# A change to a kernel

A Trainium2 kernel in Tile. Each change is traced through the code before it is run; then its result is given, and at the end why.

## The inputs

From the reference program:

~~~python
D_MODEL = 1024
BATCH = 1
SEQ = 512
DEPTH = 2
DEC_BATCH = 8
DEC_SEQ = 8
PAST_LEN = 4096
PAGE_SIZE = 128
GLA_H = 4
GLA_DK = 32
GLA_DV = 64
GLA_WIDTH = GLA_H * GLA_DV
GLA_GATE_RANK = 16
GLA_GATE_TEMP = 16.0
GLA_CHUNK = 16
RET_H = 4
RET_DK = 64
RET_DV = 64
RET_WIDTH = RET_H * RET_DV
RET_CHUNK = 64
ROPE_BASE = 10000.0
SSD_H = 8
SSD_P = 64
SSD_WIDTH = SSD_H * SSD_P
SSD_G = 2
SSD_N = 64
SSD_CONV_W = 4
SSD_CONV_DIM = SSD_WIDTH + 2 * SSD_G * SSD_N
SSD_CHUNK = 64
D_MIX = GLA_WIDTH + RET_WIDTH + SSD_WIDTH
MOE_GROUPS = 4
MOE_PER_GROUP = 4
MOE_EXPERTS = MOE_GROUPS * MOE_PER_GROUP
MOE_TOPK = 2
MOE_FF = 256
ALPHA = (2 * DEPTH) ** 0.25
BETA = (8 * DEPTH) ** -0.25
EPS = 1e-5
IN_WIDTHS = (GLA_H * GLA_DK, GLA_H * GLA_DK, GLA_WIDTH, GLA_GATE_RANK, GLA_WIDTH,
             RET_H * RET_DK, RET_H * RET_DK, RET_WIDTH, RET_WIDTH,
             SSD_WIDTH, SSD_CONV_DIM, SSD_H)
N_IN = sum(IN_WIDTHS)
kernel_name = 'hymba_gla_ret_ssd_hmoe_step'
~~~

The reference program's inputs, by name, type and shape:

~~~text
x_prompt: float32 [1, 512, 1024]
x_sample: float32 [8, 8, 1024]
c_prompt: float32 [1, 1024]
c_sample: float32 [8, 1024]
state_gla: float32 [2, 8, 4, 32, 64]
state_ret: float32 [2, 8, 4, 64, 64]
state_ssd: float32 [2, 8, 8, 64, 64]
state_conv: float32 [2, 8, 3, 768]
w_ada: float32 [2, 1024, 6144]
b_ada: float32 [2, 6144]
w_in: float32 [2, 1024, 3096]
gla_w_gate: float32 [2, 16, 128]
gla_b_gate: float32 [2, 128]
gla_norm: float32 [2, 256]
ret_norm: float32 [2, 256]
ssd_conv_w: float32 [2, 4, 768]
ssd_conv_b: float32 [2, 768]
ssd_dt_bias: float32 [2, 8]
ssd_a_log: float32 [2, 8]
ssd_d: float32 [2, 8]
ssd_norm: float32 [2, 512]
w_out: float32 [2, 1024, 1024]
ln1_g: float32 [2, 1024]
ln1_b: float32 [2, 1024]
moe_w_group: float32 [2, 1024, 4]
moe_b_group: float32 [2, 4]
moe_w_expert: float32 [2, 1024, 16]
moe_b_expert: float32 [2, 16]
moe_w1: float32 [2, 16, 1024, 256]
moe_w3: float32 [2, 16, 1024, 256]
moe_w2: float32 [2, 16, 256, 1024]
ln2_g: float32 [2, 1024]
ln2_b: float32 [2, 1024]
~~~

## The kernel

This version passes the check below. Parts that the changes do not touch are left out, as marked.

~~~python
import math
from contextlib import ExitStack, nullcontext
import numpy as np
import concourse.bass as bass
import concourse.tile as tile
from concourse import mybir
F32 = mybir.dt.float32
F32R = mybir.dt.float32r
I32 = mybir.dt.int32
AF = mybir.ActivationFunctionType
ALU = mybir.AluOpType
AX = mybir.AxisListType
PSUM = bass.MemoryType.PSUM
DRAM = bass.MemoryType.DRAM
L = 2
D = 1024
# ... lines 17 to 19 left out
T = 576
NT = 5
NB = 8
ALPHA = (2 * L) ** 0.25
EPS = 1e-5
NE = 16
NX = 4
NBLK = 3 * NE + NX
# ... lines 28 to 32 left out
def _tables():
# ... lines 34 to 47 left out
    for half in (64, 32, 16, 8):
# ... lines 49 to 51 left out
        lev.append(np.where(right, (j > ref) & (j <= i), (j > i) & (j <= ref)))
# ... lines 53 to 83 left out
    offs, n = {}, 0
    for k, v in cols.items():
        offs[k] = (n, v.shape[1])
        n += v.shape[1]
    const = np.concatenate(list(cols.values()), 1)
    half = 32
    inv = (10000.0 ** (-np.arange(half) / half)).astype(np.float32)
    pos = np.zeros((5, 128), np.float32)
    step = np.zeros((5, 128))
    for t in range(4):
        pos[t] = np.arange(128) + 128 * t
        step[t] = np.arange(128)
    pos[4, :64] = 4096 + np.arange(64) % 8
    step[4, :64] = np.arange(64) % 8
    ang = (pos[:, :, None] * inv[None, None, :]).astype(np.float32).astype(np.float64)
    sc = np.zeros((5, 128, 8))
    for h in range(4):
        sc[:, :, h] = gam[h] ** (step + 1)
        sc[:, :, 4 + h] = gam[h] ** (-(step + 1)) * 0.125
    cs = np.cos(ang)[:, :, None, :] * sc[:, :, :, None]
    sn = np.sin(ang)[:, :, None, :] * sc[:, :, :, None]
    rope = np.stack([cs, sn], 0).transpose(2, 0, 1, 3, 4).astype(np.float32)
    return const, offs, np.ascontiguousarray(rope)
_CONST, _OFFS, _ROPE = _tables()
def build(nc, tc, a, dbg=None):
    with ExitStack() as ctx:
        _body(nc, tc, a, ctx, dbg)
def _body(nc, tc, a, ctx, dbg):
    pe, dve, act, pool, sp = nc.tensor, nc.vector, nc.scalar, nc.gpsimd, nc.sync
    def mkpool(stack, name, bufs=1, **kw):
        if kw.get("space") is None:
            kw["reuse_waits"] = "tile"
        return stack.enter_context(tc.tile_pool(name=name, bufs=bufs, **kw))
    cpool = mkpool(ctx, "const")
    psp = mkpool(ctx, "ps", 5, space=PSUM)
    psx = mkpool(ctx, "psx", 2, space=PSUM)
    pap = mkpool(ctx, "pa", 1, space=PSUM)
    wraw = mkpool(ctx, "wraw", 3)
    wsp = mkpool(ctx, "wsp", 2)
    lp = mkpool(ctx, "lay", 1)
    dp = mkpool(ctx, "dram", 1, space=DRAM)
    turns, held = [0], []
    def ps(cols=512, pl=None):
        if pl is None:
            turns[0] += 1
            pl = psx if turns[0] % 7 > 4 and not held else psp
        return pl.tile([128, cols], F32, name="ps", tag="ps")
    def dump(name, ap):
        if dbg is not None and name in dbg:
            sp.dma_start(a["dbg_" + name], ap)
    nres = _OFFS["iota384"][0]
    cst = cpool.tile([128, nres], F32, name="cst")
    sp.dma_start(cst, a["consts"][:, 0:nres])
    def C(name, shape=None):
        o, n = _OFFS[name]
        v = cst[:, o:o + n]
        if shape:
            v = v.rearrange(shape[0], **shape[1])
# ... lines 142 to 148 stand in the diff
    with ExitStack() as st:
        cp = mkpool(st, "cond")
        cT = cp.tile([128, KD, 9], F32, name="cT")
# ... lines 152 to 157 stand in the diff
    modT = {}
    feat = {}
    mod = {}
    def ada_group(l, g):
        for _ in ada_steps(l, g):
            pass
    def ada_steps(l, g):
        c0, turn = ((0, 0), (2048, 2), (4096, 0))[g]
        acc = pap.tile([128, 512], F32, name="ada", tag="ada")
        brow = lp.tile([128, 512], F32, name="brow", tag="brow", bufs=1)
        for q in range(4):
            o = c0 + 512 * ((q + turn) % 4)
            src = a["b_ada"][l:l + 1, o:o + 512]
            sp.dma_start(brow[32 * q:32 * q + 32], bass.AP(tensor=src.tensor, offset=src.offset, ap=[[0, 32], [1, 512]]))
        for k in range(KD):
            w = wraw.tile([128, 2048], F32, name="wada", tag="raw")
            sp.dma_start(w, a["w_ada"][l, 128 * k:128 * (k + 1), c0:c0 + 2048])
            for q in range(4):
                o = 512 * ((q + turn) % 4)
                pe.matmul(acc[32 * q:32 * q + 32, :], sc_[:, k, :], w[:, o:o + 512], start=(k == 0), stop=(k == KD - 1))
            yield
        s = lp.tile([128, 512], F32, name="adas", tag="adas", bufs=2)
        dve.tensor_tensor(s, acc, brow, op=ALU.add)
        mod[l, g] = s
        if g > 0:
            sp.dma_start(mrow[l][64 * g - 64:64 * g], s[64:128])
        if g == 2:
            lnq = wraw.tile([128, 2048], F32, name="lnq", tag="raw")[0:64, 0:1024].rearrange("p (i n) -> p i n", i=2)
            for i in range(2):
                for q in range(2):
                    src = a["ln"][l, i:i + 1, 512 * q:512 * (q + 1)]
                    sp.dma_start(lnq[32 * q:32 * q + 32, i], bass.AP(tensor=src.tensor, offset=src.offset, ap=[[0, 32], [1, 512]]))
            for i in range(2):
                dve.scalar_tensor_tensor(lnq[:, i], s[0:64], 1.0, lnq[:, i], op0=ALU.add, op1=ALU.mult)
            dve.tensor_tensor(lnq[:, 1], lnq[:, 1], mod[l, 1][0:64], op=ALU.add)
            for i in range(2):
                sp.dma_start(mrow[l][128 + 64 * i:192 + 64 * i], lnq[:, i])
            ab = lp.tile([128, 2, KD], F32, name="ab", tag="ab", bufs=1)
            p = ps()
            for i in range(2):
                for j in range(4):
                    c = 64 * (4 * i + j)
                    pe.transpose(p[:, c:c + 64], lnq[:, i, 128 * j:128 * (j + 1)], ident[0:64, 0:64])
            dve.tensor_copy(ab.rearrange("p i (q j) -> p i j q", j=4), p.rearrange("p (i j q r) -> p i j q r", i=2, j=4, q=2)[..., 0])
            feat[l] = ab
        if g == 0:
            m = lp.tile([128, KD, 2, 9], F32, name="modT", tag="modT", bufs=2)
            modT[l] = m
            p = ps()
            for j in range(4):
                pe.transpose(p[:, 128 * j:128 * (j + 1)], s[:, 128 * j:128 * (j + 1)], ident)
            pv = p.rearrange("p (j q b) -> p q j b", j=4, q=4)
            mv = m.rearrange("p (q j) s b -> p s q j b", j=4)
            for h in range(2):
                act.activation(mv[:, 0, h], pv[:, h, :, 0:9], AF.Copy)
                dve.tensor_scalar(mv[:, 1, h], pv[:, 2 + h, :, 0:9], 1.0, None, op0=ALU.add)
    def load_mod_rows(dst, l, i, r, at=None):
        m = mrow[l]
        at = r if at is None else at
        for h in range(2):
# ... lines 218 to 220 left out
            sp.dma_start(dst[:64 if r else 128, at, 512 * h:512 * (h + 1)],
                         bass.AP(tensor=src.tensor, offset=src.offset, ap=[[rs, 8], [0, 8], [1, 512]] if r else [[0, 128], [1, 512]]))
    def load_row(dst, src):
        sp.dma_start(dst, bass.AP(tensor=src.tensor, offset=src.offset, ap=[[0, 128], [1, src.shape[-1]]]))
# ... lines 225 to 238 left out
    def rsqrt(dst, src, tp, n, scale=1.0):
# ... lines 240 to 245 left out
        yi = y.bitcast(I32)
        dve.tensor_scalar(yi, v.bitcast(I32), 1, None, op0=ALU.logical_shift_right)
# ... lines 248 to 252 left out
    def rsqrt1(dst, src, tp, scale=1.0):
# ... lines 254 to 256 left out
        yi = y.bitcast(I32)
        dve.tensor_scalar(yi, v.bitcast(I32), 1, None, op0=ALU.logical_shift_right)
# ... lines 259 to 262 left out
    def bc(ap, axis, n):
        return ap.unsqueeze(axis).to_broadcast(list(ap.shape[:axis]) + [n] + list(ap.shape[axis:]))
    def tsl(t):
        return slice(128 * t, min(128 * (t + 1), T))
# ... lines 267 to 291 left out
    class Stream:
# ... lines 293 to 295 left out
        def ahead(self):
            if not self.next:
                return
            if self.after and len(self.next) > 8:
                after, self.after = self.after, None
                with tc.issue_after(after.ins):
# ... lines 302 to 314 left out
            self.ready.append(w)
# ... lines 316 to 366 left out
    def decays(l, S, hT, mp, z):
# ... lines 368 to 370 left out
        gadt = zp_.tile([40, T], F32, name="gadt")
# ... lines 372 to 377 left out
        rows = mp.tile([128, 24], F32, name="rows")
        load_row(rows, a["ssd_rows"][l:l + 1, :])
# ... lines 380 to 398 left out
        with ExitStack() as st:
            tp = mkpool(st, "gat", side="right")
# ... lines 401 to 423 left out
            act.activation(rows[:, 8:16], rows[:, 8:16], AF.Exp)
            dve.tensor_scalar(rows[:, 8:16], rows[:, 8:16], -1.0, None, op0=ALU.mult)
            dve.tensor_tensor(las, dt, bc(rows[:, 8:16], 1, NT), op=ALU.mult)
# ... lines 427 to 429 left out
        return la, lac, dt, las, rows
    def conv(l, S, hT, sp_):
        sc = ExitStack()
        cp_ = mkpool(sc, "conv", side="right")
        cv = sp_.tile([128, 5, T], F32, name="cv")
        bz = sp_.tile([128, 2, T], F32, name="bz")
# ... lines 436 to 442 left out
        for pc in range(3):
            wh, wl = S.take()
            for m in range(2):
# ... lines 446 to 459 left out
                acc = cp_.tile([128, T], F32, name="cacc", tag="cacc", bufs=2)
                av = acc[:, NP:T].rearrange("p (b t) -> p b t", b=8)
# ... lines 462 to 466 left out
                tt = cp_.tile([128, T], F32, name="ctanh", tag="ctanh", bufs=1)
# ... lines 468 to 478 left out
    def ssd(l, sp_, mp, norms, cv, bz, rows, dt, las, gates):
# ... lines 480 to 505 left out
        S = sp_.tile([128, 4, 64], F32, name="S")
# ... lines 507 to 510 left out
        for t in ORDER:
# ... lines 512 to 522 left out
            dve.tensor_tensor(y[:n], pxv[:n], bc(rows[:n, 16:24], 2, 64), op=ALU.mult)
# ... lines 524 to 551 left out
            if t > 0:
# ... lines 553 to 555 left out
                else:
                    cm = sp_.tile([128, 2, 8, 64], F32, name="cm")
                    pool.memset(cm, 0.0)
                    for g in range(2):
                        r = slice(64 * g, 64 * g + 64)
                        base = cm[r, g].rearrange("p b i -> p (b i)")[:, 0:1]
                        diag = bass.AP(tensor=base.tensor, offset=base.offset, ap=[list(base.ap[0]), [72, 8], [1, 8]])
# ... lines 563 to 624 left out
        norms.append(norm)
    def gla_in(S, hT, gp):
        q = gp.tile([128, T], F32, name="q")
        k = gp.tile([128, T], F32, name="k")
# ... lines 629 to 641 left out
    def gla(l, gp, q, k, v, la, lac, gates):
        sub = ExitStack()
        qx = gp.tile([128, 4, T], F32, name="qx")
# ... lines 645 to 780 left out
        diag = bass.AP(tensor=base.tensor, offset=base.offset, ap=[list(qm.ap[0]), [72, 8], [1, 8]])
# ... lines 782 to 815 left out
        dve.tensor_reduce(ms, sqt.rearrange("p t (h d) -> p (t h) d", h=4), axis=AX.X, op=ALU.add)
# ... lines 817 to 831 left out
    def ret(l, rp, qk, v, gates):
        def norm(t, n, o):
            ov = o[:n].rearrange("p (h d) -> p h d", h=4)
            st = rp.tile([128, 4, 6], F32, name="rst", tag="rst", bufs=2)
            mv = rp.tile([128, 4, 2], F32, name="rmv", tag="rmv", bufs=2)
            rs = rp.tile([128, 4], F32, name="rrs", tag="rrs", bufs=2)
            for h in range(4):
                dve.bn_stats(st[:n, h], ov[:, h])
                dve.bn_aggr(mv[:n, h], st[:n, h])
# ... lines 841 to 844 left out
        S = rp.tile([128, 2, 128], F32, name="S")
# ... lines 846 to 848 left out
        for i, t in enumerate(ORDER):
# ... lines 850 to 905 left out
            for hp in range(2):
                qm = rp.tile([128, 2, 8, 64], F32, name="qm", tag="qm", bufs=1)
                pool.memset(qm, 0.0)
                for h2 in range(2):
                    rr = slice(64 * h2, 64 * h2 + 64)
                    base = qm[rr, h2].rearrange("p b i -> p (b i)")[:, 0:1]
                    diag = bass.AP(tensor=base.tensor, offset=base.offset, ap=[list(base.ap[0]), [72, 8], [1, 8]])
# ... lines 913 to 942 left out
    def choose(t, lg, tp, R):
# ... lines 944 to 950 left out
        def first_max(tmp, x, m, iota):
            dve.scalar_tensor_tensor(tmp, x, m, iota[:n], op0=ALU.is_ge, op1=ALU.mult)
            dve.tensor_reduce(mm, tmp, axis=AX.X, op=ALU.max)
        dve.tensor_reduce(gm, gl, axis=AX.X, op=ALU.max)
# ... lines 955 to 957 left out
        dve.tensor_reduce(m1, em, axis=AX.X, op=ALU.max)
# ... lines 959 to 961 left out
        dve.tensor_reduce(m2, em, axis=AX.X, op=ALU.max)
# ... lines 963 to 1001 left out
    def counts(tp, R, tabs):
# ... lines 1003 to 1009 left out
        dve.tensor_copy(tabs[3][:, NX:NX + 3], b)
# ... lines 1011 to 1017 left out
    def left_over(R, raw, tabs):
# ... lines 1019 to 1023 left out
            return v.rearrange("p (a b) -> p a b", a=shape[0]) if len(shape) == 2 else v
        iota = tl(256)
        sp.dma_start(iota, a["consts"][:, nres + 128:nres + 384])
        p = psx.tile([128, 64], F32, name="ps", tag="ps")
        r, A = tl(NT, 2), tl(4, 16).rearrange("p (i a) e -> p i a e", i=2)
        S = [tl(256) for _ in range(2)]
        for t in ORDER:
            n = tp_(t)
            for i in range(2):
                dve.tensor_scalar(r[:n, t, i:i + 1], R["rk"][:n, t, i:i + 1], -256.0, None, op0=ALU.add)
                dve.tensor_scalar(S[i][:n], iota[:n], r[:n, t, i:i + 1], None, op0=ALU.is_equal)
            numbers(R, t, A[:n])
            place(A, S, range(2), t, p, t == ORDER[0], t == ORDER[-1])
        pc = psx.tile([128, 64], F32, name="ps", tag="ps")[:, 0:16]
        for u in ORDER:
            n = tp_(u)
            for i in range(2):
                pe.matmul(pc, ones[:n], R["oh"][:n, u, i], start=(u == ORDER[0] and i == 0), stop=(u == ORDER[-1] and i == 1))
        has = tl(2, 16)
        for b in range(2):
            dve.tensor_scalar(has[:, b], pc, 384.0 + 128 * b, None, op0=ALU.is_gt)
        xa, xb = tl(48), tl(48)
        dve.memset(xa[:, 0:16], 0.0)
        dve.memset(xb[:, 0:16], 0.0)
        dve.tensor_copy(xa[:, 16:48], has.rearrange("p b e -> p (b e)"))
        src, dst = xa, xb
        for d in (1, 2, 4, 8, 16):
            dve.tensor_tensor(dst[:, 16:48], src[:, 16:48], src[:, 16 - d:48 - d], op=ALU.add)
            src, dst = dst, src
        num = src[:, 16:48].rearrange("p (b e) -> p b e", b=2)
        pv = p.rearrange("p (b a e) -> p b a e", b=2, a=2)
        sel, jk, ds, es = tl(2, 16), tl(2, 16), tl(NX), tl(NX)[0:1]
        for j in range(NX):
            dve.scalar_tensor_tensor(sel, num, j + 1.0, has, op0=ALU.is_equal, op1=ALU.mult)
            dve.scalar_tensor_tensor(jk, pv[:, :, 0], 1.0, sel, op0=ALU.mult, op1=ALU.mult, accum_out=ds[:, j:j + 1])
            dve.scalar_tensor_tensor(jk, pv[:, :, 1], 1.0, sel, op0=ALU.mult, op1=ALU.mult, accum_out=tabs[2][:, 3 * NE + j:3 * NE + j + 1])
            dve.scalar_tensor_tensor(jk[0:1], sel[0:1], 1.0, bc(C("iota16")[0:1], 1, 2), op0=ALU.mult, op1=ALU.mult, accum_out=es[:, j:j + 1])
        c = slice(3 * NE, 3 * NE + NX)
        dve.tensor_scalar(tabs[1][:, c], ds, 4095.0, None, op0=ALU.add)
        dve.tensor_scalar(tabs[0][:, c], tabs[1][:, c], 1023, None, op0=ALU.bitwise_and)
        dve.tensor_scalar(es, es, -1.0, 16.0, op0=ALU.mult, op1=ALU.add)
        dve.tensor_scalar(tabs[3][:, 0:NX], es, NE - 1.0, None, op0=ALU.min)
    def expert_piece(l, e, i, w):
        nm = ("moe_w1", "moe_w3", "moe_w2")[i]
        src = a[nm][l, e] if isinstance(e, int) else a[nm][l, bass.ds(e, 1)].rearrange("o a b -> (o a) b")
        nk = 2 if i == 2 else KD
        sp.dma_start(w.rearrange("p (k n) -> p k n", k=nk), src.rearrange("(p k) n -> p k n", p=128))
    def expert_w(l, e, out):
        for i, w in enumerate(out):
            expert_piece(l, e, i, w)
        return list(out)
    class Ahead:
        def __init__(self, l):
            self.l, self.raw, self.z = l, [], []
        def load(self):
            self.raw = [load_w(a["w_in"][self.l, :, c:c + 256], 256) for c in (C_SZ, C_SZ + 256)]
        def split(self):
# ... lines 1081 to 1086 stand in the diff
            self.got = pool.indirect_dma_start(out=self.X, out_offset=None, in_=hbuf[:, :],
                                    in_offset=bass.IndirectOffsetOnAxis(ap=self.tabs[0][:, self.col:self.col + 1], axis=0),
                                    bounds_check=T - 1, oob_is_err=False)
        def split(self, i):
            self.w[i] = split(self.w[i], dst=self.hi())
        def turn(self):
            for h in range(2):
                p = ps(pl=self.pl)
                for k in range(4):
                    c = 512 * h + 128 * k
                    pe.transpose(p[:, 128 * k:128 * (k + 1)], self.X[:, c:c + 128], ident)
                pv = p.rearrange("p (k n) -> p k n", k=4)
                r = slice(4 * h, 4 * h + 4)
                act.activation(self.xh[:, r], pv, AF.Copy)
                dve.tensor_tensor(self.xl[:, r], pv, self.xh[:, r].bitcast(F32), op=ALU.subtract)
        def up(self, i):
            vh, vl = [w.rearrange("p (k n) -> p k n", k=KD) for w in self.w[i]]
            p = ps(256, self.pl)
            for k in range(KD):
                pe.matmul(p, self.xh[:, k], vh[:, k], start=(k == 0), stop=False)
                pe.matmul(p, self.xh[:, k], vl[:, k], start=False, stop=False)
                pe.matmul(p, self.xl[:, k], vh[:, k], start=False, stop=(k == KD - 1))
            if i == 0:
                act.activation(self.sl, p, AF.Silu)
            else:
                dve.tensor_tensor(self.slp.rearrange("p f a -> p a f"), self.sl.rearrange("p (a f) -> p a f", f=2),
                                  p.rearrange("p (a f) -> p a f", f=2), op=ALU.mult)
        def hid(self):
            p = ps(256, self.pl)
            for f in range(2):
                pe.transpose(p[:, 128 * f:128 * (f + 1)], self.slp[:, f], ident)
            pv = p.rearrange("p (f n) -> p f n", f=2)
            act.activation(self.hh, pv, AF.Copy)
# ... lines 1120 to 1126 stand in the diff
                p = ps(pl=self.pl)
                for f in range(2):
                    pe.matmul(p, hh[:, f], vh[:, f, c], start=(f == 0), stop=False)
                    pe.matmul(p, hh[:, f], vl[:, f, c], start=False, stop=False)
                    pe.matmul(p, hl[:, f], vh[:, f, c], start=False, stop=(f == 1))
                if h == 0:
                    act.activation(ys[:, c], p, AF.Copy, scale=wt[:, b:b + 1])
# ... lines 1134 to 1144 stand in the diff
            for _ in range(n):
                next(fill, None)
        for _ in fill:
            pass
    def chain(*gens):
        for g in gens:
            yield from g
    def phase_a(l, S, hT, gates, sL, z):
        ada, norms = ada_steps(0, 1) if l == 0 else iter(()), []
        with ExitStack() as st:
            mp = mkpool(st, "mix", side="right")
            la, lac, dt, las, rows = decays(l, S, hT, mp, z)
            gq = mkpool(st, "gq", side="right")
            (q, k, v), steps = gla_in(S, hT, gq)
            with ExitStack() as st2:
                sp_ = mkpool(st2, "ssd", side="right")
                cv, bz = conv(l, S, hT, sp_)
                sp_ = mkpool(st2, "ssdt", side="right")
                fill = chain(steps, tok_piece(S, hT, to_gate(gates[0])), ada)
                next(fill)
                next(fill)
                weave(ssd(l, sp_, mp, norms, cv, bz, rows, dt, las, gates), fill)
            (rqk, rv), steps = ret_in(S, hT, mkpool(sL, "retin"))
            with ExitStack() as st2:
                gp = mkpool(st2, "gla", side="right")
                fill = chain(steps, tok_piece(S, hT, to_gate(gates[1])))
                mixer = gla(l, gp, q, k, v, la, lac, gates)
                next(fill)
                next(mixer)
                next(fill)
                norms.pop()()
                weave(mixer, fill)
        return rqk, rv
    def phase_b(l, gates, nrm, gst, rqk, rv, x, R, tabs, rst, fill):
        if l == 0:
            sp.dma_start(x[0:64, 4, :], a["xs"])
            sp.dma_start(x[:, 0:4, :], a["xp"].rearrange("(t p) d -> p t d", p=128))
        else:
            sp.dma_start(x[0:64, 4, :], xdr[NP:T])
            for t in range(4):
                sp.dma_start(x[:, t, :], xdr[tsl(t)])
        rp = mkpool(rst, "rows1")
        g1 = rp.tile([128, 2, D], F32, name="g1")
        load_mod_rows(g1, l, 0, 0)
        load_mod_rows(g1, l, 0, 1)
        wr = rp.tile([128, KD, 20], F32, name="wr")
        sp.dma_start(wr, a["wr"][l, 0])
        br = rp.tile([128, 20], F32, name="br")
        load_row(br, a["br"][l:l + 1, :])
        tp = mkpool(rst, "tB")
        R["O"], R["Os"], R["A"] = rp.tile([128, NT, 16], F32, name="O"), rp.tile([128, 16], F32, name="Os"), rp.tile([128, NT, 2, 2, 16], F32, name="A")
        R["iota"] = rp.tile([128, 384], F32, name="iota")
        sp.dma_start(R["iota"], a["consts"][:, nres:nres + 384])
        wm = rp.tile([128, KD, 2, 20], F32, name="wm")
        sp.dma_start(wm[:, :, 0], a["wr"][l, 1])
        wsum = rp.tile([128, 2, 20], F32, name="wsum")
        mp = mkpool(gst, "mT", side="right")
# ... lines 1202 to 1239 left out
        rows = {}
        sums = rp.tile([128, NT, 2], F32, name="sums")
        def load_rows(r):
            for i in (2, 3):
                w = rp.tile([128, D], F32, name=f"r{i}", tag=f"r{i}", bufs=1)
                load_mod_rows(w.unsqueeze(1), l, i, r, 0)
                rows[r, i] = w
# ... lines 1247 to 1249 left out
        def stat(t):
# ... lines 1251 to 1256 left out
            if t != ORDER[-1]:
                dve.tensor_scalar(mu, sums[:n, t, 0:1], sums[:n, t, 1:2], -1.0 / D, op0=ALU.add, op1=ALU.mult)
                act.activation(hps[t][:n].rearrange("p k n -> p (k n)"), x[:n, t], AF.Square, bias=mu, accum_out=var)
                rsqrt1(rstd, var, tp, 1.0 / D)
            else:
                st = tp.tile([128, 2, 6], F32, name="bnst")
                mv = tp.tile([128, 2], F32, name="bnmv")
                for h in range(2):
                    dve.bn_stats(st[:n, h, :], x[:n, t, 512 * h:512 * (h + 1)])
                dve.bn_aggr(mv[:n], st[:n].rearrange("p a b -> p (a b)"))
# ... lines 1267 to 1270 left out
        def experts_in(t):
# ... lines 1272 to 1275 left out
            ra, rb = [rows[r, i][:n].rearrange("q (p k) -> q p k", k=KD) for i in (2, 3)]
# ... lines 1277 to 1320 left out
        def ranked(t):
            i = ORDER.index(t)
            A, S = R["A"][:tp_(t), t], hots[2 * i:2 * i + 2]
# ... lines 1324 to 1330 left out
            counts(tp, R, tabs)
# ... lines 1332 to 1336 left out
        def taken(blocks):
            j = slice(blocks[0], blocks[-1] + 1)
            pv = pt[:, 0:96].rearrange("p (j a e) -> p j a e", j=3, a=2)
            srci, dsti = [i[:, 0:3 * NE].rearrange("p (j e) -> p j e", j=3)[:, j] for i in tabs[0:2]]
            dve.tensor_scalar(dsti, pv[:, j, 0], 4095.0, None, op0=ALU.add)
            last.append(dve.tensor_scalar(srci, dsti, 1023, None, op0=ALU.bitwise_and))
        heads = ret(l, rtp, rqk, rv, gates)
        done = set()
        def advance(k, until=None):
            while k > 0 or (until is not None and until not in done):
                u = next(heads, NT)
                if u is not None:
                    done.add(u)
                if NT in done:
# ... lines 1351 to 1354 left out
        for i, t in enumerate(ORDER):
# ... lines 1356 to 1361 left out
            for _ in range(3):
# ... lines 1363 to 1374 left out
        held.append(pt)
        turned = out_turn(ORDER[0], (0, 1))
        for i, t in enumerate(ORDER):
# ... lines 1378 to 1382 left out
            for _ in range(2):
# ... lines 1384 to 1405 left out
        act.activation(tabs[2][:, 0:3 * NE].rearrange("p (j e) -> p j e", j=3),
# ... lines 1407 to 1411 left out
    def experts(last, l, x, R, tabs, rows2, rqk, rv, ahead):
        rk = rqk.rearrange("p t h s d -> p (t h s d)")
        Xs = [rk[:, 0:D], rk[:, D:2 * D], rv.rearrange("p t d -> p (t d)")[:, 0:D]]
        sl = rk[:, 2 * D:2 * D + 256], rk[:, 2 * D + 256:2 * D + 512].rearrange("p (f a) -> p f a", f=2)
        def two():
            return rows2.tile([128, 2, D], F32, name="rows", tag="rows", bufs=1)
        ln1 = two()
        tail = []
        scat = []
        with ExitStack() as sE:
# ... lines 1422 to 1424 left out
            Xs.append(ep.tile([128, D], F32, name="X3"))
# ... lines 1426 to 1430 left out
            hids.append([h3[:, 0], h3[:, 1]])
            sl2 = rv.rearrange("p t d -> p (t d)")[:, D:D + 256], lp.tile([128, 2, 128], F32, name="slp2", tag="gtanh", bufs=2)
            yss = [ep.tile([128, D], F32, name=f"ys{i}") for i in range(2)]
# ... lines 1434 to 1444 left out
            def aside(b):
                if 2 <= b < 2 + NT:
                    n, xt = tp_(b - 2), x[:tp_(b - 2), b - 2]
                    with tc.issue_after(bl[b + 1].got.ins):
# ... lines 1449 to 1456 left out
                if b == NE - 2:
# ... lines 1458 to 1460 left out
                    tail.append(g2)
            bl = [Block(b, tabs, scat, Xs[b % 2], xs[b % 2], hids[b % 2], yss[b % 2], sl, hi, psp) for b in range(NE)]
            b2 = [Block(NE + b, tabs, scat, Xs[2 + b % 2], xs[b % 2], hids[2], yss[1 - b % 2], sl2, None, psx) for b in range(NE)]
            b3 = [Block(2 * NE + b, tabs, scat, Xs[2 + b % 2], xs[b % 2], hids[3], yss[b % 2], sl2, None, psx) for b in range(NE)]
# ... lines 1465 to 1473 left out
            nx, second, third = [nc.values_load(tabs[3][0:1, NX + i:NX + i + 1], min_val=0, max_val=m)
                                 for i, m in enumerate((NX, 2 ** NE - 1, 2 ** NE - 1))]
# ... lines 1476 to 1479 left out
            with tc.issue_after(last.ins):
# ... lines 1481 to 1507 left out
                    b2[b].w = b3[b].w = bl[b].w
                    with has(b):
                        b2[b].turn()
                        with has(b, third):
                            b3[b].gather()
                        b2[b].up(0)
                        b2[b].up(1)
                        b2[b].hid()
                        with has(b, third):
                            b3[b].turn()
                            b3[b].up(0)
                            b3[b].up(1)
                            b3[b].hid()
                if b + 2 < NE:
                    with has(b + 2):
                        b2[b + 2].gather()
                if b + 1 < NE:
                    bl[b + 1].turn()
                    if b + 2 < NE:
                        bl[b + 2].gather()
                    bl[b + 1].split(1)
                if b > 0:
                    bl[b - 1].down()
                    bl[b - 1].scatter()
                if b < NE:
                    bl[b].hid()
                aside(b)
            raw = rows2.tile([128, 2048], F32, name="wraw", tag="raw", bufs=1)
            his = [pair(w2p) for _ in range(2)]
            with ExitStack() as sI:
                for j in range(NX):
                    sI.enter_context(tc.If(nx > j))
                    if j == 0:
                        left_over(R, raw, tabs)
                    q = Block(3 * NE + j, tabs, scat, Xs[j % 2], xs[j % 2], hids[j % 2], yss[j % 2], sl,
                              iter([his[0], his[1], his[0]]).__next__, psx)
                    e = sp.value_load(tabs[3][0:1, j:j + 1], min_val=0, max_val=NE - 1)
                    q.w = [raw] * 3
                    q.gather()
                    for i in range(2):
                        expert_piece(l, e, i, raw)
                        q.split(i)
                    q.turn()
                    q.up(0)
                    q.up(1)
                    expert_piece(l, e, 2, raw)
                    q.split(2)
                    q.hid()
                    q.down()
                    q.scatter()
        return tail[0]
    def combine(l, x, g2, rqk, sG, then, mid=None):
        rp = mkpool(sG, "comb")
        done, chains, loads = [], [], []
        rk = rqk.rearrange("p t h s d -> p (t h s d)")
        bufs = [[rp.tile([128, D], F32, name=f"y{c}{i}") for c in "ab"] for i in range(2)] + [[rk[:, 0:D], rk[:, D:2 * D]]]
        def sums(t):
            n, r = tp_(t), int(t == 4)
# ... lines 1566 to 1574 stand in the diff
                dve.tensor_tensor(ya[:n], ya[:n], g2[:n, r], op=ALU.mult)
            st = rp.tile([128, 4], F32, name="cst", tag="cst", bufs=2)
            dve.scalar_tensor_tensor(xt, ya[:n], 1.0, xt, op0=ALU.mult, op1=ALU.add, accum_out=st[:n, 0:1])
            dve.tensor_scalar(st[:n, 1:2], st[:n, 0:1], -1.0 / D, None, op0=ALU.mult)
            act.activation(ya[:n], xt, AF.Square, bias=st[:n, 1:2], accum_out=st[:n, 2:3])
            return st, add
        def norm(t, st):
            n = tp_(t)
            xt = x[:n, t]
            rsqrt1(st[:n, 3:4], st[:n, 2:3], rp, 1.0 / D)
            if mid is None:
                chains.append(dve.tensor_scalar(st[:n, 0:1], st[:n, 1:2], st[:n, 3:4], None, op0=ALU.mult))
                act.activation(xt, xt, AF.Identity, scale=st[:n, 3:4], bias=st[:n, 0:1])
            else:
                chains.append(dve.scalar_tensor_tensor(xt, xt, st[:n, 1:2], mid[:n], op0=ALU.add, op1=ALU.mult))
                act.activation(xt, xt, AF.Copy, scale=st[:n, 3:4])
            return then(t)
        for t in ORDER:
            st, add = sums(t)
            done.append(norm(t, st))
            yield add, loads[-1]
    def feat_ab(l, tp):
        m = modT[l]
        if l == 0:
            return m[:, :, 1], m[:, :, 0]
        lnT = tp.tile([128, 2, KD], F32, name="lnT")
        sp.dma_start(lnT, a["lnT"][l - 1])
        A = tp.tile([128, KD, 9], F32, name="fA")
        B = tp.tile([128, KD, 9], F32, name="fB")
        dve.tensor_tensor(A, m[:, :, 1], bc(lnT[:, 0], 2, 9), op=ALU.mult)
        dve.tensor_tensor(B, m[:, :, 1], bc(lnT[:, 1], 2, 9), op=ALU.mult)
        dve.tensor_tensor(B, B, m[:, :, 0], op=ALU.add)
        return A, B
    def enter(l, gst, hst, ahead=None):
        gp = mkpool(gst, "gates", side="right")
        gates = [gp.tile([128, NT, 256], F32, name=f"gate{i}") for i in range(4)]
        pool.memset(gates[0][64:128, 4], 0.0)
        nrm = gp.tile([128, 8], F32, name="nrm")
        sp.dma_start(nrm, a["normT"][l])
        hh = mkpool(hst, "hh", side="right")
        hT = [hh.tile([128, KD, T], F32R, name=f"hT{i}") for i in range(2)]
        S = Stream(l, [hh.tile([128, KD * 40], F32R, name=f"w40{i}") for i in range(2)])
        if ahead:
            S.next = S.next[2:]
            zw = ahead.z
        else:
            zw = [S.take(), S.take()]
        late = []
        def tile_in(t, xt, AB, tp):
            last = make_hT(t, xt, hT, *AB, tp)
            late.append(t)
            if len(late) > 1:
                tile_z()
            return last
        def tile_z():
            t = late.pop(0)
            for h in range(2):
                tok_chunk(hT, zw[h], t, lambda p, n: to_gate(gates[2 + h])(t, p, n))
        return gates, nrm, hT, S, tile_in, tile_z
    gst, hst = ExitStack(), ExitStack()
    ada_group(0, 0)
    gates, nrm, hT, S, tile_in, tile_z = enter(0, gst, hst)
    with ExitStack() as sX:
        xp = mkpool(sX, "xA")
        x = xp.tile([128, NT, D], F32, name="x")
        sp.dma_start(x[0:64, 4, :], a["xs"])
        for t in range(4):
            sp.dma_start(x[:, t, :], a["xp"][tsl(t)])
        AB = feat_ab(0, xp)
        for t in ORDER:
            tile_in(t, x[:tp_(t), t], AB, xp)
    for l in range(L):
        with ExitStack() as sL:
            rqk, rv = phase_a(l, S, hT, gates, sL, tile_z)
            hst.close()
            xp = mkpool(sL, "xB")
            x = xp.tile([128, NT, D], F32, name="x")
            rt = lp.tile([128, 256], F32, name="route", tag="gtanh", bufs=2)
# ... lines 1653 to 1659 stand in the diff
                gst.close()
            for _ in fill:
                pass
            ahead = Ahead(l + 1) if l + 1 < L else None
            rows2 = mkpool(sL, "rows2")
            g2 = experts(last, l, x, R, tabs, rows2, rqk, rv, ahead)
            def norm_rows():
                ln2 = rows2.tile([128, 2, D], F32, name="ln2", tag="raw", bufs=1)
                for i in range(2):
                    load_row(ln2[:, i], a["ln"][l, 2 + i:3 + i, :])
                return ln2
            with ExitStack() as sG:
                if l + 1 < L:
                    gst, hst = ExitStack(), ExitStack()
                    gates, nrm, hT, S, tile_in, tile_z = enter(l + 1, gst, hst, ahead)
                    fp = mkpool(sG, "fab")
                    AB = feat_ab(l + 1, fp)
                    def then(t):
                        n = tp_(t)
                        return tile_in(t, x[:n, t], AB, fp)
                    for i, (add, load) in enumerate(combine(l, x, g2, rqk, sG, then)):
                        if i == 2:
                            S.after = load
                    with tc.issue_after(load.ins):
# ... lines 1684 to 1690 stand in the diff
                else:
                    ln2 = norm_rows()
                    def then(t):
                        n = tp_(t)
                        o = pool.tensor_tensor(x[:n, t], x[:n, t], ln2[:n, 1], op=ALU.add)
                        sp.dma_start(a["yp"][tsl(t)] if t < 4 else a["ys"], x[:n, t])
                        return o
                    for _ in combine(l, x, g2, rqk, sG, then, ln2[:, 0]):
                        pass
_H = [("xp", (NP, D)), ("xs", (NS, D)), ("cT", (128, KD, 9)), ("consts", _CONST.shape), ("rope", _ROPE.shape),
      ("w_ada", (L, D, 6 * D)), ("b_ada", (L, 6 * D)), ("w_in", (L, D, 3096)), ("gate_w", (L, 17, 128)),
      ("ssd_rows", (L, 24)), ("normT", (L, 128, 8)), ("conv_w", (L, 128, 6, 5)), ("st_conv", (L, 128, 6, 8, 3)),
      ("st_gla", (L, 128, 8, 64)), ("st_ret", (L, 128, 2, 8, 64)), ("st_ssd", (L, 128, 8, 256)),
      ("w_out", (L, D, D)), ("ln", (L, 4, D)), ("lnT", (L, 128, 2, KD)), ("wr", (L, 2, 128, KD, 20)), ("br", (L, 20)),
      ("moe_w1", (L, NE, D, 256)), ("moe_w3", (L, NE, D, 256)), ("moe_w2", (L, NE, 256, D))]
_O = [("yp", (NP, D)), ("ys", (NS, D)), ("gla_p", (L, 128, 64)), ("ret_p", (L, 128, 2, 64)), ("ssd_p", (L, 128, 4, 64)),
      ("conv_p", (L, 128, 6, 3)), ("gla_s", (L, 128, 8, 64)), ("ret_s", (L, 128, 2, 8, 64)), ("ssd_s", (L, 128, 8, 256)),
      ("conv_s", (L, 128, 6, 24))]
def _lay(i):
    c = np.concatenate
    i = {k: np.asarray(v) for k, v in i.items()}
    o = {}
    o["xp"] = i["x_prompt"].reshape(NP, D)
    o["xs"] = i["x_sample"].reshape(NS, D)
    o["cT"] = c([i["c_prompt"], i["c_sample"]], 0).T.reshape(KD, 128, 9).transpose(1, 0, 2)
    o["consts"] = _CONST
    o["rope"] = _ROPE
    o["gate_w"] = c([i["gla_w_gate"], i["gla_b_gate"][:, None]], 1)
    o["ssd_rows"] = c([i["ssd_dt_bias"], i["ssd_a_log"], i["ssd_d"]], 1)
    o["normT"] = c([i["gla_norm"], i["ret_norm"], i["ssd_norm"]], 1).reshape(L, 8, 128).transpose(0, 2, 1)
    o["conv_w"] = c([i["ssd_conv_w"], i["ssd_conv_b"][:, None]], 1).reshape(L, 5, 6, 128).transpose(0, 3, 2, 1)
    o["st_conv"] = i["state_conv"].reshape(L, NB, 3, 6, 128).transpose(0, 4, 3, 1, 2)
    o["st_gla"] = i["state_gla"].transpose(0, 2, 3, 1, 4).reshape(L, 128, NB, 64)
    o["st_ret"] = i["state_ret"].reshape(L, NB, 2, 2, 64, 64).transpose(0, 3, 4, 2, 1, 5).reshape(L, 128, 2, NB, 64)
    o["st_ssd"] = i["state_ssd"].reshape(L, NB, 2, 4, 64, 64).transpose(0, 2, 4, 1, 3, 5).reshape(L, 128, NB, 256)
    o["ln"] = np.stack([i["ln1_g"], i["ln1_b"], i["ln2_g"], i["ln2_b"]], 1)
    o["lnT"] = o["ln"][:, 2:4].reshape(L, 2, KD, 128).transpose(0, 3, 1, 2)
    wr = c([i["moe_w_group"], i["moe_w_expert"]], 2)
    o["wr"] = np.stack([wr.reshape(L, 128, KD, 20), wr.reshape(L, KD, 128, 20).transpose(0, 2, 1, 3)], 1)
    o["br"] = c([i["moe_b_group"], i["moe_b_expert"]], 1)
    for k in ("w_ada", "b_ada", "w_in", "w_out", "moe_w1", "moe_w3", "moe_w2"):
        o[k] = i[k]
    return {k: np.ascontiguousarray(o[k]) for k, _ in _H}
def _unlay(r):
    gp = r["gla_p"].reshape(L, 1, 4, 32, 64)
    rp = r["ret_p"].reshape(L, 2, 64, 2, 64).transpose(0, 3, 1, 2, 4).reshape(L, 1, 4, 64, 64)
    sp = r["ssd_p"].reshape(L, 2, 64, 4, 64).transpose(0, 1, 3, 2, 4).reshape(L, 1, 8, 64, 64)
    cp = r["conv_p"].transpose(0, 3, 2, 1).reshape(L, 1, 3, 768)
    gs = r["gla_s"].reshape(L, 4, 32, NB, 64).transpose(0, 3, 1, 2, 4)
    rs = r["ret_s"].reshape(L, 2, 64, 2, NB, 64).transpose(0, 4, 3, 1, 2, 5).reshape(L, NB, 4, 64, 64)
    ss = r["ssd_s"].reshape(L, 2, 64, NB, 4, 64).transpose(0, 3, 1, 4, 2, 5).reshape(L, NB, 8, 64, 64)
    cs = r["conv_s"].reshape(L, 128, 6, NB, 3).transpose(0, 3, 4, 2, 1).reshape(L, NB, 3, 768)
    out = (r["yp"].reshape(1, NP, D), r["ys"].reshape(NB, 8, D), gp, rp, sp, cp, gs, rs, ss, cs)
    return tuple(np.ascontiguousarray(x) for x in out)
def kernel(**inputs):
    import concourse.bacc as _bacc
    from concourse.bass_utils import run_bass_kernel_spmd as _run
    nc = _bacc.Bacc("TRN2", target_bir_lowering=False, num_devices=1)
    arrays = _lay(inputs)
    aps = {}
    for name, _ in _H:
# ... lines 1752 to 1759 left out
~~~

## The check

Each version is built for the chip and then run in the instruction-level simulator with its race detector on. The run must end, and the outputs must be finite and agree with the reference within bounds. A version can fail by a data race, a semaphore race, a deadlock, NaN or inf, wrong values, a read of memory that it has not written, or a refusal by the build. The simulator fills memory that was never written with NaN and refuses most reads of bytes that still belong to an earlier tile. Tile gives a tile its slot at its first write; tiles of one tag take their slots in the order in which the code first writes them, while other ready work may be reordered; a deadlock over slots is found when the kernel is built.

## Change 1, to the kernel above

~~~diff
--- before.py
+++ after.py
@@ -142,7 +142,7 @@
         return v
     ident, U, SL, ones = C("ident"), C("U"), C("SL"), C("ones")
     hbuf = dp.tile([T, D], F32, name="hbuf")
-    ybuf = dp.tile([1024 + T, D], F32, name="ybuf")
+    ybufs = [dp.tile([T, D], F32, name=f"ybuf{l}") for l in range(L)]
     xdr = dp.tile([T, D], F32, name="xdr")
     mrow = [dp.tile([256, 512], F32, name=f"mrow{l}") for l in range(L)]
     sc_ = cpool.tile([128, KD, 32], F32, name="scond")
@@ -152,6 +152,11 @@
         sp.dma_start(cT, a["cT"])
         ch = cp.tile([128, KD, 9], F32, name="ch")
         pool.memset(sc_, 0.0)
+        zero = cp.tile([128, D], F32, name="zero")
+        pool.memset(zero, 0.0)
+        for y in ybufs:
+            sp.dma_start(y[0:512].rearrange("(t p) d -> p t d", p=128), bass.AP(tensor=zero.tensor, offset=zero.offset, ap=[list(zero.ap[0]), [0, 4], [1, D]]))
+            sp.dma_start(y[512:T], zero[0:64])
         dve.tensor_scalar(ch, cT, 0.5, None, op0=ALU.mult)
         act.activation(cT, ch, AF.Tanh)
         dve.scalar_tensor_tensor(sc_[:, :, 0:9], cT, 1.0, ch, op0=ALU.add, op1=ALU.mult)
@@ -1081,6 +1086,7 @@
             self.z.append(split(self.raw.pop(0)))
     class Block:
         def __init__(self, col, tabs, scat, X, x, hid, ys, sl, hi, pl):
+            self.l = tabs[4]
             self.col, self.tabs, self.scat, self.hi, self.pl = col, tabs, scat, hi, pl
             self.X, (self.xh, self.xl), (self.hh, self.hl), self.ys, (self.sl, self.slp) = X, x, hid, ys, sl
         def gather(self):
@@ -1120,7 +1126,7 @@
             dve.tensor_tensor(self.hl, pv, self.hh.bitcast(F32), op=ALU.subtract)
         def down(self):
             b, hh, hl, ys = self.col, self.hh, self.hl, self.ys
-            _, dsti, wt, _ = self.tabs
+            wt = self.tabs[2]
             vh, vl = [w.rearrange("p (f n) -> p f n", f=2) for w in self.w[2]]
             for h in range(2):
                 c = slice(512 * h, 512 * (h + 1))
@@ -1134,11 +1140,9 @@
                 else:
                     dve.tensor_scalar(ys[:, c], p, wt[:, b:b + 1], None, op0=ALU.mult)
         def scatter(self):
-            st = pool.indirect_dma_start(out=ybuf[:, :], in_=self.ys, in_offset=None,
-                                         out_offset=bass.IndirectOffsetOnAxis(ap=self.tabs[1][:, self.col:self.col + 1], axis=0),
-                                         bounds_check=1024 + T - 1, oob_is_err=False)
-            for o in self.scat:
-                tc.declare_no_dep(st.ins, o.ins, reason="rows are distinct")
+            st = pool.indirect_dma_start(out=ybufs[self.l][:, :], in_=self.ys, in_offset=None,
+                                         out_offset=bass.IndirectOffsetOnAxis(ap=self.tabs[0][:, self.col:self.col + 1], axis=0),
+                                         bounds_check=T - 1, oob_is_err=False, compute_op=ALU.add)
             self.scat.append(st)
     def weave(main, fill, n=1):
         for _ in main:
@@ -1566,9 +1570,8 @@
             xt = x[:n, t]
             i = ORDER.index(t)
             ya, yb = bufs[i % 3]
-            for y, i in ((ya, 0), (yb, 1)):
-                loads.append(sp.dma_start(y[:n], ybuf[1024 * i + 128 * t:1024 * i + 128 * t + n]))
-            add = (pool if done else dve).tensor_tensor(ya[:n], ya[:n], yb[:n], op=ALU.add)
+            loads.append(sp.dma_start(ya[:n], ybufs[l][128 * t:128 * t + n]))
+            add = loads[-1]
             with ExitStack() as order:
                 for o in [x[-1] for x in (done[-2:-1], chains[-1:] if mid is None else chains[-2:-1]) if x]:
                     order.enter_context(tc.issue_after(o.ins))
@@ -1653,7 +1656,7 @@
             R = dict(oh=rt[:, 0:160].rearrange("p (t i e) -> p t i e", t=NT, i=2), w=rt[:, 160:170].rearrange("p (t i) -> p t i", t=NT),
                      rk=rt[:, 170:180].rearrange("p (t i) -> p t i", t=NT))
             tabs = [xp.tile([128, NBLK], I32, name="srci"), xp.tile([128, NBLK], I32, name="dsti"),
-                    xp.tile([128, NBLK], F32, name="wslot"), xp.tile([1, NX + 3], I32, name="ebi")]
+                    xp.tile([128, NBLK], F32, name="wslot"), xp.tile([1, NX + 3], I32, name="ebi"), l]
             with ExitStack() as rst:
                 fill = chain(ada_steps(l, 2), *[ada_steps(l + 1, g) for g in range(2) if l + 1 < L])
                 last = phase_b(l, gates, nrm, gst, rqk, rv, x, R, tabs, rst, fill)
@@ -1684,7 +1687,7 @@
                         ln2 = norm_rows()
                     for t in ORDER:
                         n = tp_(t)
-                        with tc.issue_after(add.ins):
+                        if True:
                             pool.tensor_tensor(x[:n, t], x[:n, t], ln2[:n, 0], op=ALU.mult)
                             pool.tensor_tensor(x[:n, t], x[:n, t], ln2[:n, 1], op=ALU.add)
                         sp.dma_start(xdr[128 * t:128 * t + n], x[:n, t])
~~~

### Trace

1. The hunks, in order.
 - `ybuf` [1600, 1024] becomes `ybufs`, two DRAM tiles [576, 1024], one per layer.
 - `cond` gains a tile `zero` [128, 1024], a GpSimd memset and two sync-queue stores per layer buffer.
 - `Block.__init__` takes `self.l = tabs[4]`.
 - `down` reads `wt = self.tabs[2]` instead of unpacking four items.
 - `scatter` now adds into `ybufs[self.l]`, is indexed by `tabs[0]`, has bound T - 1, and loses its `declare_no_dep` loop.
 - `sums` loads one tile `ya`; the tensor add goes and `add` names the load.
 - `tabs` gets `l` as fifth item.
 - The `issue_after(add.ins)` around two GpSimd ops becomes `if True`.

2. Zero fill. `zero` is one partition row of 4096 bytes, written whole by `pool.memset(zero, 0.0)` before the stores are traced. For the first store the destination `y[0:512].rearrange("(t p) d -> p t d", p=128)` is [128, 4, 1024] with the DRAM side carrying the blocking. The source pattern is partition step, then [0, 4], then [1, 1024]: also [128, 4, 1024]. The repeat lies on the source side, which the Trainium skill's DMA page allows (a source may repeat), and dim 0 alone steps partitions. The second store covers rows 512..575 from 64 partitions. 512 + 64 = 576 = T, so every row of both buffers is written.

3. Does the hand-built pattern hide the read from dependency tracking? It names `zero.tensor`, as the `diag` and broadcast patterns in the kernel do with their own tensors, so the access belongs to the same tile. The store waits on the memset, and the slot's release waits on the stores. The two stores of one layer go to disjoint rows. The extra 4 KiB exists only in `cond`, which closes before `x`, the gates and the expert tiles are opened; no sum is needed.

4. Index. Which number does `tabs[0]` hold? `taken` writes `dsti = pv + 4095`, then `srci = dsti & 1023`. An empty slot has pv = 0, so dsti = 4095 and srci = 1023. An occupied one had dsti = 1024*i + token under the old layout, since the old `combine` read rows from `1024 * i + 128 * t`. For token 5 with choice 1, dsti = 1029 and srci = 5. For token 575 with choice 1, dsti = 1599 and srci = 575. So srci is the token row, and the gather already uses it with the same bound.

5. Are empty slots dropped? Srci 1023 exceeds `T - 1` = 575 and `oob_is_err=False`, so they are skipped; before, 4095 exceeded 1599 likewise. Up to 128 slots repeating 1023 therefore never write.

6. The left-over blocks: `left_over` fills `tabs[1][:, c]` from ds + 4095 and `tabs[0][:, c]` from the same mask, for columns 48..51. `sel` may match nothing, giving ds = 0 and again 1023. Both tables cover all 52 columns.

7. Uniqueness inside one DMA. The DMA page warns that an accumulating scatter with a repeated index lands only one addend. A block belongs to one expert (column b, NE + b and 2*NE + b are expert b's first, second and third 128 slots). A token chooses two different experts: m1 and then m2 come from successive `tensor_reduce(..., op=ALU.max)` calls on `em`. The masking between them is among lines left out, but the old two-row layout with rank per expert has each choice occupy one slot of its expert. If both choices could be one expert the reference top-2 would already be missed. So one DMA names each token once.

8. Order between DMAs. The two addends of a token come from two blocks. The DMA page says an accumulate reads and later writes its destination, and that a write landing in between is lost; only the completion semaphore orders them. Are these now ordered? The `for o in self.scat: tc.declare_no_dep(...)` is gone, so each scatter has a write-after-write edge on `ybufs[l]` against the previous one, and Tile turns it into a wait on that DMA's completion. The first scatter also gets an edge against the zero stores on the sync queue, and a scatter in a conditional block is traced by the same hook. The suspicion closes at the removed loop.

9. Does serialising make a cycle? A scatter waits on earlier-traced scatters only. In trip b = 6, `bl[8].gather` is traced before `bl[5].scatter`, and `aside` is ordered behind `bl[7].got`, traced one trip earlier. Every new edge points backward in program order. `yss[b % 2]` is refilled after its scatter ends, as its own tile edge demands. Slower, but acyclic as far as the printed lines show.

10. Engine legality. Accumulate in a DMA is allowed only on the software path; this one is issued as `pool.indirect_dma_start`, with `ys` and the destination both F32, so there is no cast. `compute_op=ALU.add` is a new keyword; the DMA page names an accumulate-add indirect scatter as a thing that exists. The exact signature is not shown by any line.

11. Values. `down` writes `ys` scaled by `wt` for both halves, so each row ends as 0 + w0*y0 + w1*y1. The old code computed w0*y0 + w1*y1. Addition order may swap between two addends, which changes nothing for two terms on zero. Layer 1 uses its own zeroed buffer, so layer 0's sums do not leak in; `tabs` is rebuilt each layer with the current `l`.

12. Does `tabs` with five items break an unpack? The one printed unpack, in `down`, was changed. `tabs[0:2]`, `tabs[2]` and `tabs[3]` are unaffected. Lines 1003–1017 and 1465–1507 are partly left out; no printed line unpacks the whole list.

13. `combine`. `loads.append(sp.dma_start(ya[:n], ybufs[l][128 * t:128 * t + n]))`: at t = 4, n = 64, rows 512..575; at t = 3, rows 384..511. This is read-after-write on the scatters, so it waits for the last of them, conditional ones included. The VectorE multiply then reads `ya` after the load. `yb` tiles `y0b`, `y1b` are never written or read, so they take no access. The former inner loop rebound `i`, but no later line in `sums` reads it.

14. `add` as a DMA. `yield add, loads[-1]` gives the same instruction twice; `S.after = load` and `issue_after(load.ins)` still receive a sync-queue instruction. Nothing else uses `add`, as the `if True` replaces its last reader. That removed edge was issue order between GpSimd ops; the data order for `x[:n, t]` and `ln2` comes from their tile accesses (the norm's writes, `tile_in`'s reads, and the `ln2` loads), so no race follows.

15. Weighing. No certain fault was found. The riskiest access is the accumulating scatter, where two additions to one token row could be lost; it closes because the `declare_no_dep` loop is removed and indices within one block are distinct. What remains is builder acceptance of the accumulate argument and unprinted lines that might name `ybuf` or unpack `tabs`; after that a subtle accumulate problem showing as wrong values. The forecast is that the version passes, at the cost of serialised scatters.

Verdict before the run: it passes the check (chance of passing: 77 in 100).

### Result

The version passed the check.

## Why change 1 passed

A near version produced NaN or inf:

~~~text
NonfiniteError: ybuf_81 has 65536 nan elements, 100%
~~~

From that version to this one (the hunks that bear on the fault; 4 others are left out):

~~~diff
--- before.py
+++ after.py
@@ -143,5 +143,5 @@
     ident, U, SL, ones = C("ident"), C("U"), C("SL"), C("ones")
     hbuf = dp.tile([T, D], F32, name="hbuf")
-    ybuf = dp.tile([1024 + T, D], F32, name="ybuf")
+    ybufs = [dp.tile([T, D], F32, name=f"ybuf{l}") for l in range(L)]
     xdr = dp.tile([T, D], F32, name="xdr")
     mrow = [dp.tile([256, 512], F32, name=f"mrow{l}") for l in range(L)]
@@ -153,4 +153,9 @@
         ch = cp.tile([128, KD, 9], F32, name="ch")
         pool.memset(sc_, 0.0)
+        zero = cp.tile([128, D], F32, name="zero")
+        pool.memset(zero, 0.0)
+        for y in ybufs:
+            sp.dma_start(y[0:512].rearrange("(t p) d -> p t d", p=128), bass.AP(tensor=zero.tensor, offset=zero.offset, ap=[list(zero.ap[0]), [0, 4], [1, D]]))
+            sp.dma_start(y[512:T], zero[0:64])
         dve.tensor_scalar(ch, cT, 0.5, None, op0=ALU.mult)
         act.activation(cT, ch, AF.Tanh)
@@ -1135,5 +1141,5 @@
                     dve.tensor_scalar(ys[:, c], p, wt[:, b:b + 1], None, op0=ALU.mult)
         def scatter(self):
-            st = pool.indirect_dma_start(out=ybuf[:, :], in_=self.ys, in_offset=None,
+            st = pool.indirect_dma_start(out=ybufs[self.l][:, :], in_=self.ys, in_offset=None,
                                          out_offset=bass.IndirectOffsetOnAxis(ap=self.tabs[0][:, self.col:self.col + 1], axis=0),
                                          bounds_check=T - 1, oob_is_err=False, compute_op=ALU.add)
@@ -1565,7 +1571,6 @@
             i = ORDER.index(t)
             ya, yb = bufs[i % 3]
-            for y, i in ((ya, 0), (yb, 1)):
-                loads.append(sp.dma_start(y[:n], ybuf[1024 * i + 128 * t:1024 * i + 128 * t + n]))
-            add = (pool if done else dve).tensor_tensor(ya[:n], ya[:n], yb[:n], op=ALU.add)
+            loads.append(sp.dma_start(ya[:n], ybufs[l][128 * t:128 * t + n]))
+            add = loads[-1]
             with ExitStack() as order:
                 for o in [x[-1] for x in (done[-2:-1], chains[-1:] if mid is None else chains[-2:-1]) if x]:
~~~

An accumulate-add scatter reads its destination before writing it (the DMA skill page), so each destination row needs defined contents first. `pool.memset(zero, 0.0)` and the stores to `y[0:512]` and `y[512:T]` supply them: 512 + 64 = 576 rows in each layer's buffer. Tile's dependencies put the scatters after those stores.

The near version already had `compute_op=ALU.add` and the `tabs[0]` index, but kept one unzeroed `ybuf`. Its scatters added to memory the simulator fills with NaN. Its `sums` also still read rows `1024 * i + 128 * t`, while indices bounded by `T - 1` never reach row 1024, so the second choice's rows were never written.

The message's 65536 elements are 64 × 1024, which fits a load in `sums` at t = 4, where n = 64. Rows 512–575 would be NaN from adding to NaN, rows 1536–1599 from never being written; the message does not say which load it was. The passing version zeroes both buffers and loads `ybufs[l]` once.

The other risk is a lost addition between scatters. It closes because the `declare_no_dep` loop is gone, so Tile orders each scatter behind the one before by its completion.

On a chip. No chip run of this version is shown, and a pass in the simulator leaves that open.

The trace in hindsight. The forecast was right. Step 2 decided the initial contents, with 512 + 64 = 576, and step 8 the order of the accumulates; step 11 then gives the sum on zero.

Step 13 is false in "`y0b`, `y1b`": `f"y{c}{i}"` makes `yb0` and `yb1`.

Step 7 leaned on the left-out masking between the two maxima, and step 10 guessed that the builder takes `compute_op`. The pass settles that acceptance, and step 15's doubt about unprinted lines that might unpack the whole list or name `ybuf`.

To carry over. When a scatter is changed from plain writes to accumulate-add, check that every destination row is initialised and ordered before the first add, that the reader uses the new row layout, and that any declared independence between the scatters is withdrawn.
